# A change to a kernel

A Trainium2 kernel in raw Bass. Each change is traced through the code before it is run; then its result is given, and at the end why.

## The inputs

From the reference program:

~~~python
D_MODEL = 1024
BATCH = 1
SEQ = 256
DEPTH = 2
HEAD_DIM = 64
MIX_WIDTH = D_MODEL
MOBA_HEADS = 6
MLSTM_HEADS = 4
SWA_Q_HEADS = 6
SWA_KV_HEADS = 2
MOBA_WIDTH = MOBA_HEADS * HEAD_DIM
MLSTM_WIDTH = MLSTM_HEADS * HEAD_DIM
SWA_Q_WIDTH = SWA_Q_HEADS * HEAD_DIM
SWA_KV_WIDTH = SWA_KV_HEADS * HEAD_DIM
MOBA_BLOCK = 256
MOBA_TOPK = 3
MOBA_Q_CHUNK = 64
MLSTM_CHUNK = 64
CONV_WIDTH = 4
SWA_WINDOW = 128
ROPE_THETA = 10000.0
D_FF = 4 * D_MODEL
NORM_EPS = 1e-6
IN_SPLITS = (MOBA_WIDTH, MOBA_WIDTH, MOBA_WIDTH, SWA_Q_WIDTH, SWA_KV_WIDTH, SWA_KV_WIDTH, 2 * MLSTM_WIDTH, MLSTM_WIDTH, MLSTM_WIDTH, MLSTM_HEADS, MLSTM_HEADS)
IN_WIDTH = sum(IN_SPLITS)
GRID_W = 64
NA_HEADS = 8
NA_HEAD_DIM = 64
NA_WIN_ROWS = 8
NA_WIN_COLS = 16
NA_QCOL_BLOCK = NA_WIN_COLS
NA_KCOL_BLOCK = 2 * NA_WIN_COLS
SW_HEADS = 8
SW_KV_HEADS = 2
SW_HEAD_DIM = 64
SW_WINDOW = 128
SW_BLOCK = 128
REL_BUCKETS = 32
REL_MAX_DIST = 128
D_FF_2 = 2816
N_BRANCHES = 2
EPS = 1e-6
NEG = -1e30
def setup_inputs(seed=0):
    out = dict(first_inputs(seed))
    for name, value in second_inputs(seed + 1).items():
        if name != "x":
            out[name + "_2"] = value
    return out
def setup_inputs(seed=0):
    import zlib
    import numpy as np
    out = dict(_drawn_inputs(seed))
    spreads = {}
    factors = {'conv_b': 4.1,
     'igate_b': 8.0,
     'mlstm_norm': 4.509,
     'moba_q_norm': 8.0,
     'moba_k_norm': 8.0,
     'swa_q_norm': 8.0,
     'swa_k_norm': 8.0,
     'swa_sinks': 3.648,
     'ffn1_norm_2': 4.041,
     'mix_norm_2': 4.414,
     'b_gate_2': 8.0,
     'na_q_norm_2': 8.0,
     'na_k_norm_2': 8.0,
     'na_rpb_2': 8.0,
     'sw_q_norm_2': 8.0,
     'sw_k_norm_2': 8.0,
     'sw_sink_2': 8.0,
     't5_rel_table_2': 8.0,
     'ffn2_norm_2': 4.126}
    for name, (base, spread) in spreads.items():
        noise = np.random.default_rng([zlib.crc32(name.encode()), seed]).standard_normal(out[name].shape)
        drawn = base * np.exp(spread * noise) if base else spread * noise
        out[name] = __import__('jax').numpy.asarray(drawn.astype(out[name].dtype))
    for name, factor in factors.items():
        out[name] = (out[name] * factor).astype(out[name].dtype)
    return out
~~~

## The kernel

This version passes the check below. Parts that the changes do not touch are left out, as marked.

~~~python
from contextlib import ExitStack
import numpy as np
import concourse.bass as bass
from concourse import mybir
from concourse.alu_op_type import AluOpType as ALU
F32 = mybir.dt.float32
F32R = mybir.dt.float32r
ACT = mybir.ActivationFunctionType
X = mybir.AxisListType.X
P = 128
S = 256
T = S // P
D = 1024
DC = D // P
DEPTH = 2
HD = 64
EPS = 1e-6
MASK = 1e30
HIGHEST = 3.0e38
FF1 = 4 * D
MOBA, LSTM, SWA, SWA_KV = 6, 4, 6, 2
WINDOW1 = 128
TAPS = 4
# ... lines 24 to 28 left out
ZXQK, ZXI, ZXF, ZMV, ZSV, ZXV, ZXO = (sum(WIDTH1[m] for m in ORDER1[:ORDER1.index(n)])
                                      for n in ("xqk", "xi", "xf", "mv", "sv", "xv", "xo"))
QK1 = 2 * MOBA + SWA + SWA_KV
GRID_W = 64
GRID_H = S // GRID_W
NA, SW, SW_KV = 8, 8, 2
NA_ROWS, NA_COLS = 8, 16
RPB_H, RPB_W = 2 * NA_ROWS - 1, 2 * NA_COLS - 1
WINDOW2 = 128
BUCKETS, MAX_DIST = 32, 128
FF2 = 2816
NAW, SWQW, SWKVW = NA * HD, SW * HD, SW_KV * HD
IN2 = 3 * NAW + SWQW + 2 * SWKVW + 2 * D
ZQA, ZKA, ZVA = 0, NAW, 2 * NAW
ZQS = 3 * NAW
ZKS = ZQS + SWQW
ZVS = ZKS + SWKVW
ZG = ZVS + SWKVW
REL = 2 * S
SWA_ORDER = [h + k * (SWA // SWA_KV) for h in range(SWA // SWA_KV) for k in range(SWA_KV)]
SW_ORDER = [h + k * (SW // SW_KV) for h in range(SW // SW_KV) for k in range(SW_KV)]
HALF = 1024
SLAB = 2 * HALF
RAW, RING = 3, 4
PROBS = 4
TAIL = 3
AHEAD = 3
GROUP = 512
# ... lines 57 to 60 left out
def groups(width):
    return [(c, min(GROUP, width - c)) for c in range(0, width, GROUP)]
def by_columns(name, rows, c0, w):
    chunks = rows // P
    n = HALF // w
    while chunks % n or (chunks // n) % 2 and chunks // n > 1:
        n -= 1
    return [(name, list(range(k, k + n)), c0, w) for k in range(0, chunks, n)]
def by_rows(name, order):
    return [(name, [k], 0, D) for k in order]
IN2_GROUPS = groups(ZG) + [(ZG + c, w) for c, w in groups(2 * D)]
Y_AT = 4
OUT_ORDER = [0, 1, 2, 5, 6, 7, 3, 4]
def plan1():
    plan = []
    for c0, w in groups(IN1):
        plan += by_columns("w_in", D, c0, w)
    plan += by_rows("w_out", OUT_ORDER)
    for c0, w in groups(FF1):
        plan += by_columns("w_up", D, c0, w)
    return plan + by_rows("w_down", range(FF1 // P))
def plan2():
    plan = []
    def ffn(n):
        for c0, w in groups(FF2):
            plan.extend(by_columns(f"ffn{n}_w_gate_2", D, c0, w))
            plan.extend(by_columns(f"ffn{n}_w_up_2", D, c0, w))
        plan.extend(by_rows(f"ffn{n}_w_down_2", range(FF2 // P)))
# ... lines 89 to 102 left out
    def __init__(self):
        self.unit = 0
        self.made = 0
        self.fills = {}
        self.release = {}
        self.turns = 0
        self.marks = {}
    def fill(self, bank, released_by=None):
        n = self.fills[bank] = self.fills.get(bank, 0) + 1
        before = self.release.get(bank)
        self.release[bank] = released_by
        return n, before
    def mark(self, name, n=1):
        self.marks[name] = self.marks.get(name, 0) + n
        return self.marks[name]
def build(nc, a, out):
    ctx = ExitStack()
    with ctx:
        at = [-(-nc.sbuf_base // 64) * 64]
        def sb(name, shape, dt=F32, offset=None):
            size = 4 * int(np.prod(shape[1:]))
            if offset is None:
                offset = at[0]
                at[0] += -(-size // 32) * 32
            return nc.alloc_sbuf_tensor_at(name, shape, dt, offset=offset)
        def sem(name):
            return ctx.enter_context(nc.semaphore(name))
# ... lines 130 to 173 left out
        def over(name, shape):
            t = sb(name, shape, offset=o[0])
            o[0] += 4 * int(np.prod(shape[1:]))
            return t
# ... lines 178 to 217 left out
        acc = [ctx.enter_context(nc.psum_tensor(f"acc{i}", [P, GROUP], F32)) for i in range(4)]
        sc = [ctx.enter_context(nc.psum_tensor(f"sc{i}", [P, GROUP], F32)) for i in range(2)]
        tp = [ctx.enter_context(nc.psum_tensor(f"tp{i}", [P, GROUP], F32)) for i in range(2)]
        const_in = sem("const_in")
        x_in = sem("x_in")
        t5_dram = nc.dram_tensor("t5_by_distance", [SW, REL], F32).ap()
        na_skew = nc.dram_tensor("na_skew", [DEPTH, P, T, NA, S], F32).ap()
# ... lines 225 to 232 left out
        t5_skew = nc.dram_tensor("t5_skew", [P, T, SW, S], F32).ap()
# ... lines 234 to 255 left out
        def wait(eng, what):
            if what is not None:
                eng.wait_ge(what[0], what[1])
        def tick(eng, b, chain, ins):
            ins.then_inc(chain, 1)
            eng.wait_ge(chain, b.mark("chain"))
# ... lines 262 to 339 left out
            def step():
                n = units.pop(0)
                if n == 0:
                    for w in before:
                        wait(pe, w)
                wait(pe, need(n))
                pe.wait_ge(s["unit_lo"], first + n + 1)
                products(b, plan, first + n, hi, lo, [acc[i] for i in banks], n == 0, n == n_units - 1, 0)\
                    .then_inc(s["units_used"], 1)
            return step
        def stream_done(b, banks, n_units):
            b.unit += n_units
            return [(acc_full[i], b.mark(f"acc_full{i}")) for i in banks[:-1]] + [(s["units_used"], b.unit)]
        def turn_fills(b):
            for f in range(DC // 2):
                b.turns += 1
                q = b.mark("tp") - 1
                bank = q % 2
                n, before = b.fill(("tp", bank), (s["turn_lo"], b.turns))
                yield f, bank, n, before, b.turns
        def pe_turn(pe, b, src, need):
            fills = list(turn_fills(b))
            def do(n):
                for f, bank, _, before, k in fills[:n]:
                    wait(pe, need(f))
                    wait(pe, before)
                    for i in range(2):
                        for t in range(T):
                            c = 2 * f + i
                            mm = nc.tensor.transpose(tp[bank][:, i * S + t * P:i * S + (t + 1) * P],
                                                     src(t, c), ident[:, :])
                    mm.then_inc(tp_full[bank], 1)
                del fills[:n]
            return do
        def turned(b, turn, per=2, last=None):
            last = b.turns if last is None else last
            def need(n):
                if n in (3 - per, 4 - per):
                    turn(1)
                return (s["turn_lo"], last - 3 + n * per // 2)
            return need
        def act_turn(act, b, gain):
            fills = list(turn_fills(b))
            def do(n):
                for f, bank, k, _, _ in fills[:n]:
                    act.wait_ge(tp_full[bank], k)
                    for i in range(2):
                        c = 2 * f + i
                        g = 1.0 if gain is None else pcol[:, gain + c:gain + c + 1]
                        ins = nc.scalar.activation(a_hi[:, c, :], tp[bank][:, i * S:(i + 1) * S], ACT.Identity,
                                                   scale=g)
                    ins.then_inc(s["turn_hi"], 1)
                del fills[:n]
# ... lines 393 to 395 left out
            def do(n):
                for f, bank, _, _, k in fills[:n]:
                    dve.wait_ge(s["turn_hi"], k)
                    for i in range(2):
                        c = 2 * f + i
                        g = 1.0 if gain is None else pcol[:, gain + c:gain + c + 1]
                        ins = nc.vector.scalar_tensor_tensor(out=a_lo[:, c, :], in0=tp[bank][:, i * S:(i + 1) * S],
                                                             scalar=g, in1=a_hi[:, c, :].bitcast(F32),
                                                             op0=ALU.mult, op1=ALU.subtract)
                    ins.then_inc(s["turn_lo"], 1)
                del fills[:n]
            return do
        def act_next(b, split, turn, more=0):
            split(b.unit + 1)
            turn(2)
            split(b.unit + more + 2)
            turn(1)
            split(b.unit + more + 3)
            turn(1)
        def dve_next(b, split, add, turn):
            split(b.unit + 1)
            if add is not None:
                add(3)
            turn(1)
            if add is not None:
                add(1)
            turn(1)
            split(b.unit + 2)
            turn(1)
            split(b.unit + 3)
            turn(1)
        def act_norm(act, b, need):
            wait(act, need)
            for t in range(T):
                ins = nc.scalar.activation(work[:, t * D:(t + 1) * D], x[:, t, :], ACT.Square,
                                           accum_out=ss2[:, t:t + 1])
            ins.then_inc(s["ssx_ready"], 1)
            b.mark("norm")
        def dve_norm(dve, b):
            n = b.mark("norm")
            dve.wait_ge(s["ssx_ready"], n)
            nc.vector.tensor_scalar(ms2[:, :], ss2[:, :], 1.0 / D, EPS, ALU.mult, ALU.add).then_inc(s["msx_ready"], 1)
        def zero_halves(kz):
            nc.gpsimd.memset(kz[HD:P, :, 0, :], 0.0)
            nc.gpsimd.memset(kz[0:HD, :, 1, :], 0.0).then_inc(s["kz_ready"], 1)
        def pool_norm(pool, b):
            n = b.mark("norm")
            pool.wait_ge(s["msx_ready"], n)
            nc.gpsimd.tensor_tensor(rstd[:, :], ms2[:, :], half[:, 0:T], ALU.pow).then_inc(s["rstd_ready"], 1)
        def dve_add_x(dve, b, scale, n_units):
            banks = list(enumerate(stream_done(b, range(4), n_units)))
            def do(k):
                for i, full in banks[:k]:
                    wait(dve, full)
                    n, t = i // T, i % T
                    xs = x[:, t, n * GROUP:(n + 1) * GROUP]
                    nc.vector.scalar_tensor_tensor(out=xs, in0=acc[i][:, :], scalar=scale, in1=xs, op0=ALU.mult,
                                                   op1=ALU.add).then_inc(s["x_new"], 1)
                    b.mark("x_new")
                del banks[:k]
            return do
        def released_x(b):
            m = b.marks.get("x_new", 0)
            return [(s["x_new"], m + 1 + i) for i in range(4)]
        def layer_end(eng, name, b):
            eng.sem_inc(layer_done, 1)
            eng.wait_ge(go[name], 1)
            eng.sem_clear(go[name])
        blk = ctx.enter_context(nc.Block())
        BASE = (("pcol1", pcol1), ("ident", ident), ("neg_half", half))
        CONSTS = ((pcol2, "pcol2"), (rope_c, "rope_c"), (rope_s, "rope_s"), (mask_m, "mask_m"), (mask_s, "mask_s"),
                  (pick, "pick"), (mask_n, "mask_n"), (ones, "ones"), (onehot, "onehot"))
        n_const = len(CONSTS) + 2
        STAGES = 4
# ... lines 470 to 515 left out
        def x_need(b, to_come=0):
            k = b.marks.get("x_new", 0) + to_come
            return lambda f: (s["x_new"], k - 2 + 2 * (f // 2))
        def x_chunk(t, c):
            return x[:, t, c * P:(c + 1) * P]
        GCOL_AT = 7
        QK_GROUP = (QK1 * HD - 1) // GROUP
        CONV_AFTER = (ZXF + LSTM - 1) // GROUP + 1
# ... lines 524 to 553 left out
            def turn_heads(n):
                for f, bank, _, before in fills[:n]:
                    wait(pe, before)
                    for i in range(2):
                        for t in range(T):
                            c = (2 * f + i) * P
                            mm = nc.tensor.transpose(tp[bank][:, i * S + t * P:i * S + (t + 1) * P],
                                                     qk[:, t, c:c + P], ident[:, :])
                    mm.then_inc(tp_full[bank], 1)
                del fills[:n]
            def beside(i):
                if i != GCOL_AT:
                    return
                wait(pe, gcol_before)
                pe.wait_ge(s["gate_rows"], 1)
                for t in range(T):
                    for j in range(2):
                        c = (2 * t + j) * LSTM
                        mm = nc.tensor.transpose(acc[gcol_bank][:, c:c + LSTM], g_row[:, j, t * P:(t + 1) * P],
                                                 ident[0:LSTM, 0:LSTM])
                mm.then_inc(acc_full[gcol_bank], 1)
# ... lines 575 to 577 left out
            def chunk_ready(n):
                if n == Y_AT:
                    pe.wait_ge(s["y_ready"], 1)
                    wait(pe, before)
                    for i in range(2):
                        for t in range(T):
                            mm = nc.tensor.transpose(tp[bank][:, i * S + t * P:i * S + (t + 1) * P],
                                                     lstm_h[:, t, i * P:(i + 1) * P], ident[:, :])
                    mm.then_inc(tp_full[bank], 1)
                return (s["pair_lo"], min(n, OUT_ORDER.index(3)) + 1)
# ... lines 588 to 605 left out
        def hidden_fills(b, width):
            for f in range(width // (2 * P)):
                k = b.mark("hid")
                q = b.mark("tp") - 1
                bank = q % 2
                n, before = b.fill(("tp", bank), (s["hid_lo"], k))
                yield f, bank, n, before, k
        def pe_hidden(pe, b, g, width):
            pe.wait_ge(s["act_ready"], b.mark("act_ready"))
            for f, bank, n, before, k in hidden_fills(b, width):
                wait(pe, before)
                for i in range(2):
                    for t in range(T):
                        c = (2 * f + i) * P
                        mm = nc.tensor.transpose(tp[bank][:, i * S + t * P:i * S + (t + 1) * P],
                                                 act_out[g % 2][:, t, c:c + P], ident[:, :])
                mm.then_inc(tp_full[bank], 1)
        def act_hidden(act, b, g, width):
            for f, bank, n, before, k in hidden_fills(b, width):
                act.wait_ge(tp_full[bank], n)
                c = g * (GROUP // P) + 2 * f
                nc.scalar.activation(h_hi[:, c:c + 2, :], tp[bank][:, :].rearrange("p (c s) -> p c s", s=S),
                                     ACT.Copy).then_inc(s["hid_hi"], 1)
        def dve_hidden(dve, b, g, width):
            for f, bank, n, before, k in hidden_fills(b, width):
                dve.wait_ge(s["hid_hi"], k)
                c = g * (GROUP // P) + 2 * f
                nc.vector.tensor_tensor(h_lo[:, c:c + 2, :], tp[bank][:, :].rearrange("p (c s) -> p c s", s=S),
                                        h_hi[:, c:c + 2, :].bitcast(F32), ALU.subtract).then_inc(s["hid_lo"], 1)
        def next_tp(b, released_by):
            q = b.mark("tp") - 1
            bank = q % 2
            n, before = b.fill(("tp", bank), released_by)
            return bank, n, before
        def conv_fill(b):
            return next_tp(b, (s["conv_seen"], b.mark("conv")))
        def gate_fill(b):
            return next_tp(b, (s["gates_seen"], 1))
        def heads_fill(b):
            return next_tp(b, (s["heads_t"], b.mark("heads")))
        def gcol_fill(b):
            _, before = b.fill(("acc", 0), (s["gcol_ready"], 1))
            return 0, b.mark("acc_full0"), before
        def y_fill(b):
            k = b.mark("pair")
            return (*next_tp(b, (s["pair_lo"], k)), k)
        HEADS1 = []
# ... lines 653 to 667 left out
        def head_fills(b, heads):
            soft = [i for i, h in enumerate(heads) if h["kind"] != "lstm"]
            plan = []
            for i, h in enumerate(heads):
# ... lines 672 to 684 left out
                elif i % 2 == 0:
                    pair = b.mark("pair")
                    bank = 2 + (pair - 1) % 2
                    _, before = b.fill(("acc", bank), (s["pair_lo"], pair))
                    e["o"] = (bank, b.mark(f"acc_full{bank}"), before)
                    e["pair"] = pair
                else:
                    e["o"] = plan[-1]["o"]
                    e["pair"] = plan[-1]["pair"]
                plan.append(e)
            return plan
        def pe_heads(pe, b, heads, after_two=None, beside=None):
            fills = head_fills(b, heads)
            hT, kz, probT = (hT1, kz1, probT1) if heads is HEADS1 else (hT2, kz2, probT2)
            z = z1 if heads is HEADS1 else z2
            full = heads is HEADS2
            n = len(heads)
            def scores(i):
                h = heads[i]
                bank, k, before = fills[i]["sc"]
                q, kk = hT[:, h["q"], :], kz[:, h["k"], h["half"], :]
                pe.wait_ge(s["heads_t"], 7 if full else 2 if i < 4 else 4 if i < MOBA else 5)
                if i == 0:
                    pe.wait_ge(s["kz_ready"], 1)
                if h["kind"] == "lstm":
                    if h["h"] == 0:
                        pe.wait_ge(s["silu_conv"], 3)
                    dbank, dk, dbefore = fills[i]["d"]
                    wait(pe, dbefore)
                    nc.tensor.matmul(acc[dbank][:, 0:P], pick[:, h["h"], :], g_u[:, 0:P], start=True, stop=True)
                    nc.tensor.matmul(acc[dbank][:, P:3 * P], pick[:, h["h"], :], g_u[:, :], start=True,
                                     stop=True).then_inc(acc_full[dbank], 1)
                wait(pe, before)
                if full:
                    nc.tensor.matmul(sc[bank][:, 0:S], q[:, 0:P], kk, start=True, stop=True)
                    nc.tensor.matmul(sc[bank][:, S:2 * S], q[:, P:S], kk, start=True, stop=True)\
                        .then_inc(sc_full[bank], 1)
                else:
                    nc.tensor.matmul(sc[bank][:, 0:P], q[:, 0:P], kk[:, 0:P], start=True, stop=True)
                    nc.tensor.matmul(sc[bank][:, P:3 * P], q[:, P:S], kk, start=True, stop=True)\
                        .then_inc(sc_full[bank], 1)
            def turn(i):
                bank, k, before = fills[i]["tp"]
                pe.wait_ge(s["prob_ready"], i + 1)
                wait(pe, before)
                blocks = 4 if full else 3
                src = prob[i % PROBS]
                for j in range(blocks):
                    frm = (j % 2) * 2 + j // 2 if full else j
                    mm = nc.tensor.transpose(tp[bank][:, j * P:(j + 1) * P], src[:, frm * P:(frm + 1) * P],
                                             ident[:, :])
                mm.then_inc(tp_full[bank], 1)
            def values(i):
                h = heads[i]
                bank, k, before = fills[i]["o"]
                pT = probT[:, (i % 2) * GROUP:(i % 2 + 1) * GROUP]
                pe.wait_ge(s["probT_ready"], i + 1)
                if i == 0 and not full:
                    pe.wait_ge(s["z_act"], 2 * len(groups(IN1)))
                v = [z[:, t, h["v"]:h["v"] + HD] for t in range(T)]
                if h["kind"] == "lstm":
                    m = h["h"]
                    if m == 0:
                        wait(pe, before)
                    ob = acc[bank][:, :].rearrange("p (t h d) -> p t h d", t=T, d=HD)
                    nc.tensor.matmul(ob[:, 0, m, :], pT[:, 0:P], v[0], start=True, stop=True)
                    nc.tensor.matmul(ob[:, 1, m, :], pT[:, P:2 * P], v[0], start=True, stop=False)
                    mm = nc.tensor.matmul(ob[:, 1, m, :], pT[:, 2 * P:3 * P], v[1], start=False, stop=True)
                    if m == LSTM - 1:
                        mm.then_inc(acc_full[bank], 1)
                    return
                if h["half"] == 0:
                    wait(pe, before)
                p0 = h["half"] * HD
                ob = acc[bank][p0:p0 + HD, 0:S]
                if full:
                    nc.tensor.matmul(ob, v[0], pT[:, 0:S], start=True, stop=False)
                    mm = nc.tensor.matmul(ob, v[1], pT[:, S:2 * S], start=False, stop=True)
                else:
                    nc.tensor.matmul(ob, v[0], pT[:, 0:S], start=True, stop=False)
                    mm = nc.tensor.matmul(ob[:, P:S], v[1], pT[:, 2 * P:3 * P], start=False, stop=True)
                if h["half"] == 1:
                    mm.then_inc(acc_full[bank], 1)
            for i in range(PROBS):
                scores(i)
                if i == 1 and after_two is not None:
                    after_two()
            for i in range(n + 1):
                if i < n:
                    turn(i)
                if i >= 1:
                    values(i - 1)
                if beside is not None:
                    beside(i)
                if i + PROBS < n:
                    scores(i + PROBS)
        def dve_heads(dve, b, heads, beside=None):
            fills = head_fills(b, heads)
            full = heads is HEADS2
            n = len(heads)
            tiles = [slice(0, S), slice(S, 2 * S)] if full else [slice(0, P), slice(P, 3 * P)]
            dve.wait_ge(s["sink_ready"], 1)
            def first(i):
                h, p = heads[i], i % PROBS
                bank, k, before = fills[i]["sc"]
                if i >= PROBS:
                    tb, tk, _ = fills[i - PROBS]["tp"]
                    dve.wait_ge(tp_full[tb], tk)
                if h["kind"] == "lstm":
                    dbank, dk, _ = fills[i]["d"]
                    dve.wait_ge(acc_full[dbank], dk)
                    nc.vector.tensor_tensor(prob[p][:, 0:3 * P], acc[dbank][:, 0:3 * P], mask_m[:, :],
                                            ALU.add).then_inc(s["d_seen"], 1)
                    return
                dve.wait_ge(sc_full[bank], k)
                for t in range(T):
                    extra = h["bias"][:, t, h["h"], :] if full else h["mask"][:, tiles[t]]
                    start = HIGHEST if h["sink"] is None else nsink[:, h["sink"]:h["sink"] + 1]
                    ins = nc.vector.tensor_tensor_reduce(prob[p][:, tiles[t]], sc[bank][:, tiles[t]], extra, 1.0,
                                                         start, ALU.add, ALU.min, nmx[:, p, t:t + 1])
                ins.then_inc(s["score_seen"], 1)
            def second(i):
                h, p = heads[i], i % PROBS
                dve.wait_ge(s["exp_done"], i + 1)
                if h["kind"] == "lstm":
                    bank, k, before = fills[i]["sc"]
                    dve.wait_ge(sc_full[bank], k)
                    for t in range(T):
                        ins = nc.vector.scalar_tensor_tensor(out=prob[p][:, tiles[t]], in0=sc[bank][:, tiles[t]],
                                                             scalar=HD ** -0.5, in1=prob[p][:, tiles[t]],
                                                             op0=ALU.mult, op1=ALU.mult,
                                                             accum_out=den[:, t, h["h"]:h["h"] + 1])
                    ins.then_inc(s["prob_ready"], 1)
                    return
                total = esum
                if h["sink"] is not None:
                    tick(dve, b, dve_chain, nc.vector.tensor_tensor(tot[:, p, :], esum[:, p, :], esink[:, p, :],
                                                                    ALU.add))
                    total = tot
                tick(dve, b, dve_chain, nc.vector.reciprocal(rinv[:, p, :], total[:, p, :]))
                for t in range(T):
                    ins = nc.vector.tensor_scalar(prob[p][:, tiles[t]], prob[p][:, tiles[t]], rinv[:, p, t:t + 1],
                                                  None, ALU.mult)
                ins.then_inc(s["prob_ready"], 1)
            def pair(i):
                h = heads[i]
                if h["kind"] == "lstm" or h["half"] == 0:
                    return
                bank = fills[i]["o"][0]
                k = fills[i]["pair"]
                dve.wait_ge(s["pair_hi"], k)
                nc.vector.tensor_tensor(a_lo[:, h["chunk"], :], acc[bank][:, 0:S],
                                        a_hi[:, h["chunk"], :].bitcast(F32), ALU.subtract).then_inc(s["pair_lo"], 1)
            for i in range(n + 5):
                if i < n:
                    first(i)
                if beside is not None:
                    beside(i)
                if 2 <= i < n + 2:
                    second(i - 2)
                if i >= 5:
                    pair(i - 5)
        def sinks(heads):
            r = R_SINK if heads is HEADS1 else R2_SINK
            return prow[:, r:r + 8]
        def act_heads(act, b, heads, beside=None):
            fills = head_fills(b, heads)
            full = heads is HEADS2
            n = len(heads)
            tiles = [slice(0, S), slice(S, 2 * S)] if full else [slice(0, P), slice(P, 3 * P)]
            used = 2 * S if full else 3 * P
            probT = probT2 if full else probT1
            def exps(i):
                h, p = heads[i], i % PROBS
                if h["kind"] == "lstm":
                    act.wait_ge(s["d_seen"], h["h"] + 1)
                    for t in range(T):
                        m = gcol[:, t, 0, h["h"]:h["h"] + 1]
                        ins = nc.scalar.activation(prob[p][:, tiles[t]], prob[p][:, tiles[t]], ACT.Exp, bias=m,
                                                   scale=-1.0)
                    ins.then_inc(s["exp_done"], 1)
                    return
                soft = sum(g["kind"] != "lstm" for g in heads[:i + 1])
                act.wait_ge(s["score_seen"], soft)
                if h["sink"] is not None:
                    sk = sinks(heads)[:, h["sink"]:h["sink"] + 1]
                    nc.scalar.activation(esink[:, p, :], nmx[:, p, :], ACT.Exp, bias=sk)
                for t in range(T):
                    ins = nc.scalar.activation(prob[p][:, tiles[t]], prob[p][:, tiles[t]], ACT.Exp, scale=-1.0,
                                               bias=nmx[:, p, t:t + 1], accum_out=esum[:, p, t:t + 1])
                ins.then_inc(s["exp_done"], 1)
            def copy(i):
                bank, k, _ = fills[i]["tp"]
                act.wait_ge(tp_full[bank], k)
                nc.scalar.copy(probT[:, (i % 2) * GROUP:(i % 2) * GROUP + used], tp[bank][:, 0:used]).then_inc(s["probT_ready"], 1)
            def pair(i):
                h = heads[i]
                if h["kind"] == "lstm" or h["half"] == 0:
                    return
                bank, k, _ = fills[i]["o"]
                act.wait_ge(acc_full[bank], k)
                nc.scalar.activation(a_hi[:, h["chunk"], :], acc[bank][:, 0:S], ACT.Copy).then_inc(s["pair_hi"], 1)
            for i in range(n + 5):
                if i < n:
                    exps(i)
                if beside is not None:
                    beside(i)
                if 3 <= i < n + 3:
                    copy(i - 3)
                if i >= 5:
                    pair(i - 5)
        FILLS1 = (0, 3, 1, 4, 2)
        TYPES1 = ((0, MOBA, 0), (MOBA, SWA, 2), (MOBA + SWA, MOBA, 1), (2 * MOBA + SWA, SWA_KV, 3))
        RUNS2 = ((0, ZQA, 2 * NA), (2 * NA, ZQS, SW + SW_KV))
        TYPES2 = ((ZQA, NA), (ZKA, NA), (ZQS, SW), (ZKS, SW_KV))
        def by_head(t):
            return t.rearrange("p t (h d) -> p t h d", d=HD)
        def base_const(eng):
            eng.wait_ge(x_in, 16 * T)
            eng.wait_ge(base_in, 16 * len(BASE))
        def copy_heads(hT, kz, f, q_fills, src, tiles):
            if f < q_fills:
                return nc.scalar.copy(hT[:, 2 * f:2 * f + 2, :], src[:, :].rearrange("p (c s) -> p c s", s=S))
            j = 2 * (f - q_fills)
            for i in range(2):
                rows = slice(i * HD, (i + 1) * HD)
                ins = nc.scalar.copy(kz[rows, j:j + tiles, i, :],
                                     src[rows, 0:tiles * S].rearrange("p (c s) -> p c s", s=S))
            return ins
        def act_layer1(act, l):
            b = Book()
            act.dma_start(prow[:, 0:R1], a["prow1"][bass.ds(l, 1)].rearrange("o p n -> (o p) n")
                          .broadcast_to([P, R1])).then_inc(s["rows_in"], 16)
            zero = [0] * RAW
            def split(to):
                act_split(act, b, l, PLAN1, zero, USES1, to)
            act.wait_ge(s["cols_ready"], 1)
            act_next(b, split, act_turn(act, b, C_LN1))
            split(b.unit + RING)
            act_norm(act, b, None)
            for g, (c0, w) in enumerate(groups(IN1)):
                n = len(by_columns("", D, c0, w))
                if g == CONV_AFTER + 1:
                    for f in range(2):
                        bank, k, _ = conv_fill(b)
                        act.wait_ge(tp_full[bank], k)
                        nc.scalar.copy(xT[:, 2 * f:2 * f + 2, :], tp[bank][:, :].rearrange("p (c s) -> p c s", s=S))\
                            .then_inc(s["conv_seen"], 1)
                    gate_fill(b)
                    split(b.unit + 1 + AHEAD)
                    act.wait_ge(s["gate_abs"], 1)
                    tick(act, b, act_chain, nc.scalar.activation(g_e[:, :], g_e[:, :], ACT.Exp))
                    nc.scalar.activation(g_e[:, :], g_e[:, :], ACT.Ln, bias=1.0).then_inc(s["gate_ln"], 1)
                split(b.unit + n + AHEAD)
                full = stream_done(b, (2 * (g % 2), 2 * (g % 2) + 1), n)
                if g == 0:
                    act.wait_ge(s["rstd_ready"], 1)
                for t in range(T):
                    wait(act, full[t])
                    nc.scalar.activation(z1[:, t, c0:c0 + w], acc[2 * (g % 2) + t][:, 0:w], ACT.Identity,
                                         scale=rstd[:, t:t + 1]).then_inc(s["z_act"], 1)
                if g == QK_GROUP:
                    act.wait_ge(s["z_act"], 2 * (g + 1))
                    nc.scalar.activation(sq1[:, :, :], z1[:, :, 0:QK1 * HD], ACT.Square).then_inc(s["sq_ready"], 1)
            act.wait_ge(s["z_act"], 2 * len(groups(IN1)))
            for f in FILLS1:
                bank, k, _ = heads_fill(b)
                act.wait_ge(tp_full[bank], k)
                copy_heads(hT1, kz1, f, 3, tp[bank], 2).then_inc(s["heads_t"], 1)
            gcol_fill(b)
            def beside(i):
                if i == TAPS + 3:
                    zxo = z1[:, :, ZXO:ZXO + LSTM * HD]
                    nc.scalar.activation(zxo, zxo, ACT.Sigmoid).then_inc(s["xo_ready"], 1)
                    act.wait_ge(s["conv_done"], TAPS)
                    nc.scalar.activation(conv_sig[:, :, :], hT1[:, 6:10, :], ACT.Sigmoid)\
                        .then_inc(s["sig_conv"], 1)
                if i == GCOL_AT + 4:
                    act.wait_ge(s["gcol_ready"], 1)
                    nc.scalar.activation(floor[:, :, :], gcol[:, :, 1, :], ACT.Exp).then_inc(s["floor_ready"], 1)
            act_heads(act, b, HEADS1, beside)
            split(b.unit + Y_AT + AHEAD)
            bank, n, _, k = y_fill(b)
            act.wait_ge(tp_full[bank], n)
            nc.scalar.activation(a_hi[:, 3:5, :], tp[bank][:, :].rearrange("p (c s) -> p c s", s=S), ACT.Copy)\
                .then_inc(s["pair_hi"], 1)
            split(b.unit + DC)
            stream_done(b, range(4), DC)
            b.mark("x_new", 4)
            act_next(b, split, act_turn(act, b, C_LN2))
            split(b.unit + RING)
            act_norm(act, b, (s["x_new"], b.marks["x_new"]))
            gs = groups(FF1)
            for g, (c0, w) in enumerate(gs):
                n = len(by_columns("", D, c0, w))
                split(b.unit + n + AHEAD)
                full = stream_done(b, (2 * (g % 2), 2 * (g % 2) + 1), n)
                if g == 0:
                    act.wait_ge(s["rstd_ready"], 2)
                if g >= 2:
                    act.wait_ge(s["act_ready"], g - 1)
                for t in range(T):
                    wait(act, full[t])
                    ins = nc.scalar.activation(act_out[g % 2][:, t, :], acc[2 * (g % 2) + t][:, 0:w], ACT.Relu,
                                               scale=rstd[:, t:t + 1])
                ins.then_inc(s["relu_out"], 1)
                if g:
                    act_hidden(act, b, g - 1, gs[g - 1][1])
            act_hidden(act, b, len(gs) - 1, gs[-1][1])
            split(len(PLAN1))
            layer_end(act, "act", b)
        def dve_layer1(dve, l):
            b = Book()
            nc.vector.tensor_copy(pcol[:, 0:C1], pcol1[:, bass.ds(l, 1), :].rearrange("p o n -> p (o n)"))\
                .then_inc(s["cols_ready"], 1)
            dve.wait_ge(s["cols_ready"], 1)
            def split(to):
                dve_split(dve, b, PLAN1, to)
            dve_next(b, split, None, dve_turn(dve, b, C_LN1))
            split(b.unit + RING)
            dve_norm(dve, b)
            for g, (c0, w) in enumerate(groups(IN1)):
                n = len(by_columns("", D, c0, w))
                if g == CONV_AFTER + 1:
                    conv_fill(b), conv_fill(b)
                    bank, k, _ = gate_fill(b)
                    dve.wait_ge(tp_full[bank], k)
                    nc.vector.tensor_scalar(g_in[:, :], tp[bank][0:LSTM, 0:S], pcol[0:LSTM, C_IB:C_IB + 1], None, ALU.add)
                    nc.vector.tensor_scalar(g_f[:, :], tp[bank][0:LSTM, S:2 * S], pcol[0:LSTM, C_FB:C_FB + 1], None,
                                            ALU.add).then_inc(s["gates_seen"], 1)
                    dve.wait_ge(s["gates_seen"], 1)
                    nc.vector.scalar_tensor_tensor(out=g_e[:, :], in0=g_f[:, :], scalar=-1.0, in1=g_f[:, :], op0=ALU.mult,
                                                   op1=ALU.min).then_inc(s["gate_abs"], 1)
                split(b.unit + min(2, n) + AHEAD)
                if g == 1:
                    dve.wait_ge(const_in, 16 * n_const)
                    dve.wait_ge(s["rows_in"], 16)
                    gain = prow[:, 0:4 * HD].rearrange("p (y d) -> p y d", d=HD)
                    for t in range(T):
                        nc.vector.tensor_tensor(rope_gc[:, t], rope_c[:, t], gain, ALU.mult)
                        for i in range(2):
                            to, frm = slice(i * 32, i * 32 + 32), slice(32 - i * 32, 64 - i * 32)
                            ins = nc.vector.tensor_tensor(rope_gs[:, t, :, to], rope_s[:, t, :, to], gain[:, :, frm],
                                                          ALU.mult)
                    ins.then_inc(s["tables_ready"], 1)
                    nc.vector.tensor_scalar(nsink[:, 0:SWA], prow[:, R_SINK:R_SINK + SWA], -1.0, None, ALU.mult)\
                        .then_inc(s["sink_ready"], 1)
                if g == QK_GROUP + 1:
                    m = T * QK1
                    dve.wait_ge(s["sq_ready"], 1)
                    tick(dve, b, dve_chain, nc.vector.tensor_reduce(ssq[:, 0:m].rearrange("p (t h) -> p t h", t=T),
                                                                    by_head(sq1[:, :, :]), X, ALU.add))
                    nc.vector.tensor_scalar(msq[:, 0:m], ssq[:, 0:m], 1.0 / HD, EPS, ALU.mult, ALU.add)\
                        .then_inc(s["ms_ready"], 1)
                if g == CONV_AFTER:
                    dve.wait_ge(s["rope_a_ready"], 1)
                    dve.wait_ge(s["rope_b_ready"], 1)
                    nc.vector.tensor_tensor(qk[:, :, :], qk[:, :, :], qk_b[:, :, :], ALU.add)\
                        .then_inc(s["rope_sum"], 1)
                split(b.unit + n + AHEAD)
                if g == QK_GROUP + 1:
                    dve.wait_ge(s["z_act"], 2 * (QK_GROUP + 1))
                    dve.wait_ge(s["tables_ready"], 1)
                    for h0, nh, y in TYPES1:
                        for t in range(T):
                            ins = nc.vector.tensor_tensor(by_head(qk[:, :, :])[:, t, h0:h0 + nh, :],
                                                          by_head(z1[:, :, 0:QK1 * HD])[:, t, h0:h0 + nh, :],
                                                          rope_gc[:, t, y:y + 1, :].broadcast_to([P, nh, HD]), ALU.mult)
                    ins.then_inc(s["rope_a_ready"], 1)
                if g == CONV_AFTER:
                    dve.wait_ge(s["rope_sum"], 1)
                    dve.wait_ge(s["rsh_ready"], 1)
                    qh = qk[:, :, :].rearrange("p t (h d) -> p (t h) d", d=HD)
                    nc.vector.tensor_tensor(qh, qh, rstd_h[:, 0:T * QK1].unsqueeze(2).broadcast_to([P, T * QK1, HD]),
                                            ALU.mult).then_inc(s["qk_ready"], 1)
                stream_done(b, (2 * (g % 2), 2 * (g % 2) + 1), n)
            for f in range(5):
                heads_fill(b)
            bank, gcol_full, _ = gcol_fill(b)
            def lstm_inputs(i):
                if i == 0:
                    dve.wait_ge(s["conv_seen"], 2)
                if i < TAPS:
                    for c in range(4):
                        wcol = pcol[:, C_CONV + c * TAPS + TAPS - 1 - i:C_CONV + c * TAPS + TAPS - i]
                        if i == 0:
                            ins = nc.vector.tensor_scalar(hT1[:, 6 + c, :], xT[:, c, :], wcol,
                                                          pcol[:, C_CONVB + c:C_CONVB + c + 1], ALU.mult, ALU.add)
                        else:
                            if c == 0:
                                dve.wait_ge(s["conv_done"], i)
                            ins = nc.vector.scalar_tensor_tensor(out=hT1[:, 6 + c, i:S], in0=xT[:, c, 0:S - i],
                                                                 scalar=wcol, in1=hT1[:, 6 + c, i:S], op0=ALU.mult,
                                                                 op1=ALU.add)
                    ins.then_inc(s["conv_done"], 1)
                if i == 4:
                    dve.wait_ge(s["gate_ln"], 1)
                    tick(dve, b, dve_chain, nc.vector.scalar_tensor_tensor(
                        out=g_f[:, :], in0=g_f[:, :], scalar=0.0, in1=g_e[:, :], op0=ALU.min, op1=ALU.subtract))
                    tick(dve, b, dve_chain, nc.vector.tensor_tensor_scan(g_cum[:, :], ones[:, :], g_f[:, :], 0.0,
                                                                         ALU.mult, ALU.add))
                if i == 5:
                    tick(dve, b, dve_chain, nc.vector.tensor_tensor(g_u[:, :], g_in[:, :], g_cum[:, :],
                                                                    ALU.subtract))
                    tick(dve, b, dve_chain, nc.vector.tensor_tensor_scan(g_m[:, :], g_u[:, :], g_u[:, :], 0.0,
                                                                         ALU.max, ALU.max))
                if i == 6:
                    nc.vector.tensor_scalar(g_row[:, 0, :], g_m[:, :], -1.0, None, ALU.mult)
                    nc.vector.scalar_tensor_tensor(out=g_row[:, 1, :], in0=g_cum[:, :], scalar=-1.0, in1=g_m[:, :],
                                                   op0=ALU.mult, op1=ALU.subtract).then_inc(s["gate_rows"], 1)
                if i == GCOL_AT + 3:
# ... lines 1096 to 1187 left out
        def pool_end(pool):
            pool.wait_ge(layer_done, 3)
            pool.sem_clear(range(min(nums), max(nums) + 1))
            for e in go.values():
                pool.sem_inc(e, 1)
# ... lines 1193 to 1214 left out
            def split(to):
                act_split(act, b, l, PLAN2, base, USES2, to)
# ... lines 1217 to 1243 left out
            def split(to):
                dve_split(dve, b, PLAN2, to)
# ... lines 1246 to 1272 left out
        def z2_released(g):
            if g < PLAIN2:
                return [(s["z_act"], g + 1), (s["z_dve"], g + 1)]
            k = PLAIN2 + 2 * (g - PLAIN2)
            return [(s["z_dve"], k + 1), (s["z_dve"], k + 2)]
        TILES2 = [c + i * P for c in (ZQA, ZQS, ZKA) for i in range(4)] + [ZKS]
        HEADS_AFTER = PLAIN2 + 2
# ... lines 1280 to 1322 left out
            def split(to):
                act_split(act, b, l, PLAN2, base, USES2, to)
# ... lines 1325 to 1378 left out
            def split(to):
                dve_split(dve, b, PLAN2, to)
# ... lines 1381 to 1478 left out
        def _(pe):
            base_const(pe)
            with pe.Fori(0, DEPTH):
                pe_layer1(pe)
            nc.tensor.matmul(acc[0][0:SW, :], t5_tab[:, :], onehot[:, :], start=True, stop=True).then_inc(t5_read, 1)
            pe.wait_ge(t5_row, 1)
            with pe.Fori(0, DEPTH):
                pe_layer2(pe)
        @blk.scalar
        def _(act):
            base_const(act)
            with act.Fori(0, DEPTH) as l:
                act_layer1(act, l)
            act.wait_ge(skewed, 16 * DEPTH * GRID_H * GRID_H)
            with act.Fori(0, DEPTH) as l:
                act_layer2(act, l)
        @blk.vector
        def _(dve):
            base_const(dve)
            with dve.Fori(0, DEPTH) as l:
                dve_layer1(dve, l)
            dve.wait_ge(t5_read, 1)
            nc.vector.tensor_copy(t5_rel[:, :], acc[0][0:SW, :]).then_inc(t5_row, 1)
            with dve.Fori(0, DEPTH) as l:
                dve_layer2(dve, l)
            dve.sem_inc(x_final, 1)
# ... lines 1505 to 1526 left out
    def by_tile(v):
        return np.ascontiguousarray(v.reshape(T, P, *v.shape[1:]).swapaxes(0, 1))
# ... lines 1529 to 1548 left out
def reordered(w, axis, first, order):
    idx = np.arange(w.shape[axis])
    idx[first:first + len(order) * HD] = (first + np.array(order)[:, None] * HD + np.arange(HD)).ravel()
    return np.take(w, idx, axis)
def slabs(plan, weights):
    outs = np.zeros((DEPTH, len(plan) // 2, P, 2, HALF), np.float32)
    for u, (name, chunks, c0, w) in enumerate(plan):
        k0 = chunks[0]
        part = weights[name][:, k0 * P:(k0 + len(chunks)) * P, c0:c0 + w]
        part = part.reshape(DEPTH, len(chunks), P, w).transpose(0, 2, 1, 3)
        outs[:, u // 2, :, u % 2, :len(chunks) * w] = part.reshape(DEPTH, P, len(chunks) * w)
    return outs.reshape(-1, P, SLAB)
def columns(*parts):
    return np.concatenate([v.reshape(DEPTH, -1, P).transpose(2, 0, 1) for v in parts], 2)
def kernel(**inputs):
# ... lines 1564 to 1588 left out
    aps = {k: nc.dram_tensor(f"in_{k}", v.shape, mybir.dt.from_np(v.dtype), kind="ExternalInput").ap()
           for k, v in arrays.items()}
    out = nc.dram_tensor("out_x", (1, S, D), F32, kind="ExternalOutput").ap()
# ... lines 1592 to 1595 left out
~~~

## The check

Each version is built for the chip and then run in the instruction-level simulator with its race detector on. The run must end, and the outputs must be finite and agree with the reference within bounds. A version can fail by a data race, a semaphore race, a deadlock, NaN or inf, wrong values, a read of memory that it has not written, or a refusal by the build. The simulator fills memory that was never written with NaN and refuses most reads of bytes that still belong to an earlier tile.

## Change 1, to the kernel above

~~~diff
--- before.py
+++ after.py
@@ -884,15 +884,15 @@
                 bank, k, _ = fills[i]["o"]
                 act.wait_ge(acc_full[bank], k)
                 nc.scalar.activation(a_hi[:, h["chunk"], :], acc[bank][:, 0:S], ACT.Copy).then_inc(s["pair_hi"], 1)
-            for i in range(n + 5):
+            for i in range(n + 6):
                 if i < n:
                     exps(i)
                 if beside is not None:
                     beside(i)
                 if 3 <= i < n + 3:
                     copy(i - 3)
-                if i >= 5:
-                    pair(i - 5)
+                if i >= 6:
+                    pair(i - 6)
         FILLS1 = (0, 3, 1, 4, 2)
         TYPES1 = ((0, MOBA, 0), (MOBA, SWA, 2), (MOBA + SWA, MOBA, 1), (2 * MOBA + SWA, SWA_KV, 3))
         RUNS2 = ((0, ZQA, 2 * NA), (2 * NA, ZQS, SW + SW_KV))
~~~

### Trace

1. The single hunk, in `act_heads`, changes the loop to `range(n + 6)` and replaces `pair(i - 5)` with `pair(i - 6)`. It moves the ScalarE wait on `acc_full[bank]`, the read of `acc[2]`/`acc[3]`, the write of `a_hi[:, h["chunk"], :]` and the increment of `s["pair_hi"]`. No operand, shape or allocation changes.

2. Coverage. `pair(i - 6)` for i = 6..n+5 runs pair(0)..pair(n-1) in the old order, so `pair_hi` still counts 1, 2, 3 and so on. `fills` comes from `head_fills` before the loop, so every wait value is unchanged. The extra trip calls `beside(n + 5)`. In layer 1 that acts only at i = 7 and i = 11. The construction of `HEADS1` and `HEADS2`, part of `head_fills` and the layer 2 `beside` are left out. The constants give n = 6 + 6 + 4 = 16 and n = 8 + 8 = 16.

3. New ScalarE order. Trip i issues exps(i), copy(i-3), pair(i-6). So pair(j) now stands behind exps(j+6) and copy(j+3). Before the change it stood behind exps(j+5) and copy(j+2) only. The question is whether exps(j+6) or copy(j+3) needs `pair_hi` of head j.

4. VectorE order, unchanged. Trip i issues first(i), second(i-2), pair(i-5). Its pair(j) for an odd softmax head does `dve.wait_ge(s["pair_hi"], k)` in trip j+5, and first(j+6) comes in trip j+6, behind that wait. The Trainium skill, page "PSUM — Partial Sum Buffer", states that the ScalarE and VectorE queues are strict FIFO, so first(j+6) cannot start until that wait is met.

5. What exps(j+6) waits on. A softmax head does `act.wait_ge(s["score_seen"], soft)`, with `soft` counted over `heads[:i + 1]`. The only printed increment is `ins.then_inc(s["score_seen"], 1)` in VectorE's first(i), one per softmax head. An lstm head does `act.wait_ge(s["d_seen"], h["h"] + 1)`, raised only by first(i) with `.then_inc(s["d_seen"], 1)`. Either kind needs first(j+6) to have run.

6. First trips, j = 1, a MOBA head by `2 if i < 4 else 4 if i < MOBA else 5`. It takes the `else` branch and shares `e["pair"]` = 1 with head 0, and it is the half-1 head of that pair.
   - ScalarE trips 0..6 issue exps(0..6), copy(0..3) and pair(0), which returns at `h["half"] == 0`.
   - VectorE trips 0..5 issue first(0..5) and second(0..3). Trip 6 issues first(6), second(4), then pair(1), which waits for `pair_hi` >= 1.
   - ScalarE trip 7 starts with exps(7). If head 7 is softmax and heads 0..7 are all softmax, it waits for `score_seen` >= 8 while the value is 7. If it is lstm, it waits for a `d_seen` value that first(7) gives.
   - first(7) is in VectorE trip 7, behind pair(1).
   - ScalarE's pair(1), the first increment of `pair_hi`, is at the end of trip 7, behind exps(7).

7. Can anything else raise `pair_hi`? The other printed increment is the `y_fill` copy into `a_hi[:, 3:5, :]`, which follows `act_heads` on the same engine and is never reached. `pair_hi` stays 0. The cycle is closed: ScalarE exps(7) waits on VectorE first(7), which waits behind VectorE pair(1), which waits on ScalarE pair(1), which stands behind exps(7). In the old code ScalarE's pair(1) sat in trip 6, ahead of exps(7), which kept the cycle open.

8. Middle and last trips. Any half-1 softmax head j with j+6 < 16 repeats the cycle (j = 1, 3, 5 and so on), so the finding does not depend on the unseen head order. For j >= 10 there is no exps(j+6), but those trips are never reached.

9. Is a race met before the stop? The read of `acc[bank][:, 0:S]` keeps `act.wait_ge(acc_full[bank], k)`. VectorE's read of `a_hi` and the bank stays behind `pair_hi`. TensorE's refill stays behind `wait(pe, before)` on `pair_lo`. `acc_full` still has one fill per bank outstanding, since the refill needs `pair_lo`. TensorE stops in its turn: turn(5) needs `prob_ready` >= 6 from second(5) in VectorE trip 7. Nothing unordered runs.

10. Weighing. The instructions and operands are the same, so the build has no new ground for refusal. The circular wait of step 7 holds on every schedule and is met in the first pass of layer 1, before any output is written. The forecast is a deadlock between ScalarE at exps(7) and VectorE at pair(1).

Verdict before the run: it deadlocks (chance of passing: 2 in 100).

### Result

The version deadlocked.

~~~text
DeadlockException: Deadlock detected!
simulate(): machine quiescent with 22 timeline(s) still parked — deadlock:
  core 0 I-5397: parked on SemWait { wait: SyncWait { sync_type: semaphore, id: 172, ant_name: Some("score_seen"), wait_mode: sem_ge_imm, wait_value: Some(8), wait_reg: None }, receive_overhead_ns: 8 }
  core 0 I-7027: parked on SemWait { wait: SyncWait { sync_type: semaphore, id: 178, ant_name: Some("pair_hi"), wait_mode: sem_ge_imm, wait_value: Some(1), wait_reg: None }, receive_overhead_ns: 7 }
[cut]
~~~

## Trying a fix

Step 7 found this cycle. I-5397, waiting for `score_seen` 8, is ScalarE's exps(7). I-7027, waiting for `pair_hi` 1, is VectorE's pair(1). The repair keeps ScalarE's `pair(i - 6)` and gives VectorE's `pair` the same distance, so first(7) precedes that wait.

~~~diff
--- before.py
+++ after.py
@@ -836,5 +836,5 @@
                 nc.vector.tensor_tensor(a_lo[:, h["chunk"], :], acc[bank][:, 0:S],
                                         a_hi[:, h["chunk"], :].bitcast(F32), ALU.subtract).then_inc(s["pair_lo"], 1)
-            for i in range(n + 5):
+            for i in range(n + 6):
                 if i < n:
                     first(i)
@@ -843,6 +843,6 @@
                 if 2 <= i < n + 2:
                     second(i - 2)
-                if i >= 5:
-                    pair(i - 5)
+                if i >= 6:
+                    pair(i - 6)
         def sinks(heads):
             r = R_SINK if heads is HEADS1 else R2_SINK
~~~

VectorE's pair(1) now follows first(7), so exps(7) can run and ScalarE can raise `pair_hi`. For consecutive softmax heads, values(j) waits for pair(j-3) in VectorE trip j+3, which needs only turn(j), scores(j+3) and earlier TensorE work. Counts and operands stay. The risk is in the left-out `beside` bodies, which get one extra trip, and in the unseen head order; both look small. Chance of passing: 90 in 100.

The patched version passed the check.

The run confirms that equal lags of 6 pass in both layers; nothing was run on a chip. This cures the circular wait and keeps the whole change. `pair_lo` is now raised one VectorE trip later, and with it the release of `acc[2]` and `acc[3]`. The forecast's "values(j) waits for pair(j-3)" holds only where `if h["half"] == 0:` does, since half-1 heads skip `wait(pe, before)`. No other printed place needs mending.

## Why change 1 failed

The rule comes from the order of the two loops: ScalarE's `pair(j)` must be issued before the first `exps` whose `first` stands behind VectorE's `pair(j)`. ScalarE's lag may therefore be at most VectorE's. Before the change both were 5, which was just inside that bound.

A chip would hang too (not run): the Trainium skill, page "PSUM — Partial Sum Buffer", states that the ScalarE and VectorE queues are strict FIFO, and these waits cannot be met in that order.

The trace in hindsight. The forecast of a deadlock was right, and steps 6 and 7 decided it.

Steps 2 and 6 rested on the left-out construction of `HEADS1` and part of `head_fills`. The awaited count of 1 shows that the first pair stalls. With heads 0 and 1 as that pair, as `i < MOBA` in `scores` indicates, the awaited count of 8 means that heads 0 to 7 are likely all softmax heads. Step 9's statement on where TensorE stops is not shown by the printed part of the message.

The patched version bears the cause out: with VectorE's lag raised to match, the same ScalarE loop runs to its end.

To carry over. When the lag of one stage in a hand-written software pipeline grows on one engine, list the waits that the stage now stands behind and follow each to its increment in the other engine's unchanged loop. If that increment is issued after a wait on the delayed stage's own semaphore, for a count that the stage can raise only once it gets past the listed wait, the two in-order queues deadlock.
